# A change to a kernel

A Trainium2 kernel in raw Bass. Each change is traced through the code before it is run; then its result is given, and at the end why.

## The inputs

From the reference program:

~~~python
D_MODEL = 1024
BATCH = 1
SEQ = 512
DEPTH = 1
GDN_HEADS = 8
GDN_HEAD_DIM = 128
GDN_WIDTH = GDN_HEADS * GDN_HEAD_DIM
GDN_CHUNK = 64
CONV_K = 5
DIL_GROUPS = ((128, 1), (512, 4), (2048, 16))
DIL_N_GROUPS = 3
DIL_HEADS_PER_GROUP = 4
DIL_HEADS = DIL_N_GROUPS * DIL_HEADS_PER_GROUP
DIL_HEAD_DIM = 128
DIL_WIDTH = DIL_HEADS * DIL_HEAD_DIM
DIL_OUT_WIDTH = DIL_HEADS_PER_GROUP * DIL_HEAD_DIM
DIL_BLOCK = 64
REL_BUCKETS = 32
REL_MAX_DIST = 1024
D_FF = 4 * D_MODEL
EPS = 1e-6
NEG = -1e30
C_QA = 0
C_KA = C_QA + GDN_WIDTH
C_VA = C_KA + GDN_WIDTH
C_ZA = C_VA + GDN_WIDTH
C_AF = C_ZA + GDN_WIDTH
C_AB = C_AF + GDN_HEADS
C_BF = C_AB + GDN_HEADS
C_BB = C_BF + GDN_HEADS
C_QB = C_BB + GDN_HEADS
C_KB = C_QB + DIL_WIDTH
C_VB = C_KB + DIL_WIDTH
C_GA = C_VB + DIL_WIDTH
C_GB = C_GA + D_MODEL
IN_COLS = C_GB + D_MODEL
GRID_W = 64
HEAD_DIM = 64
RWKV_HEADS = 8
RWKV_WIDTH = RWKV_HEADS * HEAD_DIM
DECAY_RANK = 64
ICLR_RANK = 64
GATE_RANK = 128
NA_HEADS = 8
N_GROUPS = 4
def setup_inputs(seed=0):
    out = dict(first_inputs(seed))
    for name, value in second_inputs(seed + 1).items():
        if name != "x":
            out[name + "_2"] = value
    return out
def setup_inputs(seed=0):
    import zlib
    import numpy as np
    out = dict(_drawn_inputs(seed))
    spreads = {}
    factors = {'norm1_g_2': 5.305,
     'w_up_f_2': 3.574,
     'w_up_b_2': 3.596,
     'k_a_2': 2.777,
     'lnx_g_2': 64.0,
     'lnx_b_2': 64.0,
     'q_gain_2': 25.886,
     'k_gain_2': 27.119,
     'rpb_2': 31.662,
     'b_gate_2': 25.955,
     'norm2_g_2': 11.932,
     'b_router_group_2': 64.0,
     'b_router_expert_2': 28.2,
     'k_k_2': 7.341}
    for name, (base, spread) in spreads.items():
        noise = np.random.default_rng([zlib.crc32(name.encode()), seed]).standard_normal(out[name].shape)
        drawn = base * np.exp(spread * noise) if base else spread * noise
        out[name] = __import__('jax').numpy.asarray(drawn.astype(out[name].dtype))
    for name, factor in factors.items():
        out[name] = (out[name] * factor).astype(out[name].dtype)
    return out
~~~

## The kernel

This version passes the check below. Parts that the changes do not touch are left out, as marked.

~~~python
import math
from contextlib import ExitStack, contextmanager
from collections import namedtuple
import numpy as np
import concourse.bass as bass
from concourse import mybir
F32 = mybir.dt.float32
F32R = mybir.dt.float32r
ALU = mybir.AluOpType
ACT = mybir.ActivationFunctionType
AX = mybir.AxisListType.X
U32 = mybir.dt.uint32
ds = bass.ds
P = 128
T = 512
NT = T // P
D = 1024
KT = D // P
# ... lines 19 to 36 left out
NEXP, NGRP, DE = 32, 4, 256
# ... lines 38 to 92 left out
    return bass.AP(tensor=row.tensor, offset=row.offset, ap=[[0, parts], [1, width]])
# ... lines 94 to 98 left out
    def link(self, ins):
        self.n += 1
        ins.then_inc(self.sem, 1)
        self.eng.wait_ge(self.sem, self.n)
# ... lines 103 to 106 left out
class Phase:
    def __init__(self, nc, name, sems):
        self.nc, self.name, self.names = nc, name, sems
    def __enter__(self):
        self.ctx = ExitStack()
        self.ctx.__enter__()
        self.used = []
        self.s = namedtuple("Semaphores", self.names)(*[self.sem(n) for n in self.names.split()])
        return self
    def sem(self, name):
        self.used.append(self.nc.alloc_semaphore(name=f"{self.name}_{name}"))
        return self.used[-1]
    def sems(self, name, n):
        return [self.sem(f"{name}{i}") for i in range(n)]
    def sb(self, name, shape, dt=F32):
        return self.ctx.enter_context(self.nc.sbuf_tensor(f"{self.name}_{name}", shape, dt))
    def banks(self, n=8):
        return [self.ctx.enter_context(self.nc.psum_tensor(f"{self.name}_bank{i}", [P, 512], F32)) for i in range(n)]
    def block(self):
        return self.ctx.enter_context(self.nc.Block())
    def __exit__(self, *failed):
        if failed[0] is not None:
            return False
        self.ctx.__exit__(None, None, None)
        self.nc.clear_and_free_semaphores(self.used)
        self.nc.all_engine_barrier()
        return False
def norm_phase(nc, G, name, ln_row, first=None, add_row=None, rows_dram=None):
    with Phase(nc, name, "x_in ln_in const_in mean root h_ready turned rows_out chain") as ph:
# ... lines 136 to 139 left out
        bank = ph.banks()
        block = ph.block()
        rows = [r for r in (add_row, ln_row) if r is not None]
# ... lines 143 to 202 left out
def attention_phase(nc, G, w_in, rel_bias, hot, band, lines_dram):
    W9 = 9
    with Phase(nc, "att", "small line_mm lines_ready lines_out toep proj logits logits_taken "
# ... lines 206 to 220 left out
        bank = ph.banks()
# ... lines 222 to 228 left out
        def _(sp):
# ... lines 230 to 241 left out
            with sp.Fori(1, DHG) as i:
                for n in range(W9):
                    col = sp.snap(i * P + cols[n])
                    used = sp.snap(i * W9 + (n + 1 - W9))
# ... lines 246 to 248 left out
        def _(pe):
# ... lines 250 to 262 left out
            def turn(i, rho):
                pe.wait_ge(s.p_ready, i * SIG + (rho + 1))
                pe.wait_ge(s.pt_ready, i * SIG + (rho + 1))
                for j in range(6):
                    ins = pe.transpose(bank[5 + j // 4][:, (j % 4) * P:(j % 4 + 1) * P], L[:, rho, j * P:(j + 1) * P], G.c("ident"))
                ins.then_inc(s.turned, 1)
# ... lines 269 to 298 left out
        def _(act):
            act.sem_inc(s.copied, 3)
            act.sem_inc(s.pt_ready, 1)
            with act.Fori(0, DHG) as i:
# ... lines 303 to 318 left out
                def turn(rho):
                    act.wait_ge(s.turned, i * SIG + (rho + 1))
                    act.activation(PT[:, rho % 2, 0:512], bank[5][:, :], ACT.Copy)
                    act.activation(PT[:, rho % 2, 512:768], bank[6][:, 0:256], ACT.Copy).then_inc(s.pt_ready, 1)
# ... lines 323 to 376 left out
def invert_pe(pe, G, s, NTm, Tm, Wm, Xs, banks, i2, i14, meanwhile=None):
# ... lines 378 to 426 left out
def gdn_phase(nc, G, w_in, dt_row, alog_row, convw, norm_col):
    with Phase(nc, "gdn", "small ab abs_ sc1 sc2 sc3 gd cum cums sm_ready proj cb conv silu sq ssq rn qk kvt tok "
# ... lines 429 to 473 left out
        bank = ph.banks()
# ... lines 475 to 482 left out
        def _(sp):
# ... lines 484 to 490 left out
            with sp.Fori(1, GH) as i:
                for n in range(4):
                    col = sp.snap(i * P + cols[n])
                    used = sp.snap(i * 4 + (n + 1 - 4))
# ... lines 495 to 825 left out
def products(pe, bank, left, right, pairs, start=True, stop=True):
    for n, (l, r) in enumerate(pairs):
        pe.matmul(bank, left(0, l), right(0, r), start=(start and n == 0), stop=False)
        pe.matmul(bank, left(0, l), right(1, r), start=False, stop=False)
        ins = pe.matmul(bank, left(1, l), right(0, r), start=False, stop=(stop and n == len(pairs) - 1))
    return ins
def merge_phase(nc, G, name, w_a, w_b, wg_dram, cols, gate_bias=None):
    ka, kb = w_a.shape[0] // P, w_b.shape[0] // P
    with Phase(nc, name, "h_h h_l high low mm sig part mixed bias_in bias_h") as ph:
        s = ph.s
        a_ready, b_ready, g_ready = (ph.sems(n, 2) for n in ("a_ready", "b_ready", "g_ready"))
# ... lines 837 to 845 left out
        bank = ph.banks()
# ... lines 847 to 901 left out
        def _(act):
# ... lines 903 to 917 left out
            for k in range(KT):
                act.activation(hh[:, k, :], G.hT[:, k, :], ACT.Copy).then_inc(s.h_h, 1)
# ... lines 920 to 933 left out
        def _(dve):
            dve.sem_inc(s.mixed, 2)
            for k in range(KT):
                dve.wait_ge(s.h_h, k + 1)
                dve.tensor_tensor(hl[:, k, :], G.hT[:, k, :], hh[:, k, :], ALU.subtract).then_inc(s.h_l, 1)
            if gate_bias is not None:
                dve.wait_ge(s.bias_in, 16)
            with dve.Fori(0, KT // 2) as i:
                for j in range(2):
                    if gate_bias is not None:
                        dve.wait_ge(s.mixed, i * 2 + (j + 1))
                        dve.tensor_scalar(gbh[:, j:j + 1, :], gb[:, ds(i * 2 + j, 1), :], 1.0, None, ALU.mult).then_inc(s.bias_h, 1)
                for j in range(2):
# ... lines 947 to 950 left out
                    dve.tensor_tensor(G.mT[:, ds(i * 2 + j, 1), :], sg[:, j, 0:1, :], sg[:, j, 1:2, :], ALU.add).then_inc(s.mixed, 1)
def out_phase(nc, G, name, w_out, residual):
    with Phase(nc, name, "w_h w_l m_h m_l done") as ph:
        s = ph.s
        w_ready = ph.sems("w_ready", KT)
# ... lines 956 to 958 left out
        bank = ph.banks()
# ... lines 960 to 983 left out
        def _(pool):
            for k in range(KT):
                pool.wait_ge(s.w_h, k + 1)
                pool.tensor_tensor(ws[:, k, 1], wr[:, k, :], ws[:, k, 0], ALU.subtract).then_inc(s.w_l, 1)
        @block.vector
        def _(dve):
            for k in range(KT):
                dve.wait_ge(s.m_h, k + 1)
                dve.tensor_tensor(ms[:, k, 1], G.mT[:, k, :], ms[:, k, 0], ALU.subtract).then_inc(s.m_l, 1)
# ... lines 993 to 999 left out
def ffn_phase(nc, G, groups, view_up, view_down):
    with Phase(nc, "ff", "up_in down_in up_h up_l down_h down_l h_h h_l up relu square he_h he_l down added zero") as ph:
        s = ph.s
        wu = ph.sb("wu", [P, KT, DE])
        wd = ph.sb("wd", [P, 2, D])
        wus = ph.sb("wus", [P, 2, 2, KT, DE], F32R)
        wds = ph.sb("wds", [P, 2, 2, 2, D], F32R)
        he = ph.sb("he", [P, 2, T])
# ... lines 1008 to 1011 left out
        bank = ph.banks()
        block = ph.block()
        last = groups // 2 - 1
        @block.sync
        def _(sp):
            def load_up(g):
                sp.dma_start(wu[:], view_up(g)).then_inc(s.up_in, 16)
            def load_down(g):
                sp.dma_start(wd[:], view_down(g)).then_inc(s.down_in, 16)
# ... lines 1021 to 1034 left out
        def _(pool):
            def low_up(i, j):
                pool.wait_ge(s.up_h, i * 2 + (j + 1))
                pool.tensor_tensor(wus[:, j, 1], wu[:], wus[:, j, 0], ALU.subtract).then_inc(s.up_l, 1)
            def low_down(i, j):
                pool.wait_ge(s.down_h, i * 2 + (j + 1))
                pool.tensor_tensor(wds[:, j, 1], wd[:], wds[:, j, 0], ALU.subtract).then_inc(s.down_l, 1)
# ... lines 1042 to 1051 left out
        def _(pe):
# ... lines 1053 to 1061 left out
            def down(i, j):
                pe.wait_ge(s.down_l, i * 2 + (j + 1))
                pe.wait_ge(s.he_l, i * 2 + (j + 1))
                for o in range(8):
                    t, half = o // 2, o % 2
                    pe.wait_ge(s.added, (i * 2 + j) * 8 + (o + 1))
                    ins = products(pe, bank[4 + o % 4][:, :], lambda part, f: hes[:, j, part, f, t * P:(t + 1) * P],
                                   lambda part, f: wds[:, j, part, f, half * 512:(half + 1) * 512], [(0, 0), (1, 1)])
                    ins.then_inc(s.down, 1)
# ... lines 1071 to 1080 left out
        def _(act):
            act.sem_inc(s.relu, 4)
# ... lines 1083 to 1088 left out
            def high_down(i, j):
                act.wait_ge(s.down_in, i * 32 + (j * 16 + 16))
                if not (isinstance(i, int) and i == 0):
                    act.wait_ge(s.down, i * 16 + 8 * (j - 1))
                act.activation(wds[:, j, 0], wd[:], ACT.Copy).then_inc(s.down_h, 1)
            def units(i, j):
# ... lines 1095 to 1100 left out
                if not (isinstance(i, int) and i == 0):
                    act.wait_ge(s.down, i * 16 + 8 * (j - 1))
                act.activation(hes[:, j, 0], he[:], ACT.Copy).then_inc(s.he_h, 1)
            for k in range(KT):
                act.activation(hh[:, k, :], G.hT[:, k, :], ACT.Copy).then_inc(s.h_h, 1)
# ... lines 1106 to 1125 left out
        def _(dve):
            dve.sem_inc(s.added, 4)
            for k in range(KT):
                dve.wait_ge(s.h_h, k + 1)
                dve.tensor_tensor(hl[:, k, :], G.hT[:, k, :], hh[:, k, :], ALU.subtract).then_inc(s.h_l, 1)
            dve.memset(G.Y[:], 0.0).then_inc(s.zero, 1)
            dve.wait_ge(s.zero, 1)
            def hidden(i, j):
                for f in range(2):
                    dve.wait_ge(s.relu, (i * 2 + j) * 2 + (f + 1 + 4))
                    if f == 0 and not (isinstance(i, int) and i == 0 and j == 0):
                        dve.wait_ge(s.he_l, i * 2 + j)
                    dve.tensor_tensor(he[:, f, :], rl[:, f, :], rl[:, f, :], ALU.mult).then_inc(s.square, 1)
                dve.wait_ge(s.he_h, i * 2 + (j + 1))
                dve.tensor_tensor(hes[:, j, 1], he[:], hes[:, j, 0], ALU.subtract).then_inc(s.he_l, 1)
            def add(i, j):
                for o in range(8):
                    y = G.Y[:, o // 2, (o % 2) * 512:(o % 2 + 1) * 512]
                    dve.wait_ge(s.down, (i * 2 + j) * 8 + (o + 1))
# ... lines 1145 to 1148 left out
            hidden(0, 1)
            add(0, 0)
            hidden(1, 0)
            add(0, 1)
            with dve.Fori(1, last) as i:
                hidden(i, 1)
                add(i, 0)
                hidden(i + 1, 0)
                add(i, 1)
# ... lines 1158 to 1164 stand in the diff
        s = ph.s
        wr = ph.sb("wr", [P, KT, NR])
        br = ph.sb("br", [P, NR])
        lg = ph.sb("lg", [P, NT, NR])
        w4 = ph.sb("w4", [P, 4, NT, NGRP])
        w32 = ph.sb("w32", [P, 5, NT, NEXP])
        c1 = ph.sb("c1", [P, 10, NT])
# ... lines 1172 to 1182 stand in the diff
        def _(sp):
            sp.dma_start(wr[:], w_router.rearrange("(k p) c -> p k c", p=P)).then_inc(s.ins, 16)
            sp.dma_start(br[:], bcast_rows(b_router, 1, NR)).then_inc(s.ins, 16)
        @block.tensor
        def _(pe):
            pe.wait_ge(s.ins, 32)
            for t in range(NT):
                for k in range(KT):
                    ins = pe.matmul(bank[0][:, t * NR:(t + 1) * NR], G.hT[:, k, t * P:(t + 1) * P], wr[:, k, :],
# ... lines 1192 to 1194 left out
            for t in range(NT):
                for u in range(t + 1):
                    pe.matmul(bank[1][:, t * NEXP:(t + 1) * NEXP], G.c("lt" if u == t else "ones"), both[:, u, :],
                              start=(u == 0), stop=(u == t))
            for u in range(NT):
                ins = pe.matmul(bank[1][:, NT * NEXP:(NT + 1) * NEXP], G.c("ones"), both[:, u, :], start=(u == 0), stop=(u == NT - 1))
# ... lines 1201 to 1207 stand in the diff
        def _(act):
            act.wait_ge(s.dif, 1)
            act.activation(w4[:, 1], w4[:, 1], ACT.Exp).then_inc(s.e1, 1)
            act.wait_ge(s.dif, 2)
            act.activation(c1[:, 6], c1[:, 6], ACT.Exp).then_inc(s.e2, 1)
        @block.vector
        def _(dve):
            c = Chain(dve, s.chain)
            def wide(col, n):
                return col.unsqueeze(2).to_broadcast([P, NT, n])
            def first_max(x, n, value, mask, work):
                index = G.c("idx", 0, n).unsqueeze(1).to_broadcast([P, NT, n])
                c.link(dve.tensor_reduce(value, x, AX, ALU.max))
                c.link(dve.tensor_tensor(work, x, wide(value, n), ALU.is_equal))
# ... lines 1222 to 1227 stand in the diff
            g, e = lg[:, :, 0:NGRP], lg[:, :, NGRP:NR]
            first_max(g, NGRP, c1[:, 0], w4[:, 0], w4[:, 2])
            dve.tensor_tensor(w4[:, 1], g, wide(c1[:, 0], NGRP), ALU.subtract).then_inc(s.dif, 1)
            dve.wait_ge(s.e1, 1)
            c.link(dve.tensor_reduce(c1[:, 1], w4[:, 1], AX, ALU.add))
            c.link(dve.reciprocal(c1[:, 2], c1[:, 1]))
            em, el = w32[:, 0], w32[:, 1]
            for q in range(NGRP):
                ins = dve.tensor_scalar(em[:, :, 8 * q:8 * q + 8], w4[:, 0, :, q:q + 1].to_broadcast([P, NT, 8]), 1.0, None, ALU.mult)
# ... lines 1237 to 1244 left out
            dve.tensor_tensor(c1[:, 6], c1[:, 4], c1[:, 3], ALU.subtract).then_inc(s.dif, 1)
            dve.wait_ge(s.e2, 1)
            c.link(dve.tensor_scalar(c1[:, 7], c1[:, 6], 1.0, None, ALU.add))
            c.link(dve.reciprocal(c1[:, 7], c1[:, 7]))
            c.link(dve.tensor_tensor(weight[:, :, 0], c1[:, 7], c1[:, 2], ALU.mult))
            dve.tensor_tensor(weight[:, :, 1], weight[:, :, 0], c1[:, 6], ALU.mult)
            mk = (w32[:, 2], w32[:, 3])
            dve.tensor_tensor(both[:], mk[0], mk[1], ALU.add).then_inc(s.picked, 1)
# ... lines 1253 to 1264 stand in the diff
                sh = 1 << m
                c.link(dve.tensor_copy(ne[:, dst, 0:sh], ne[:, src, 0:sh]))
                c.link(dve.tensor_tensor(ne[:, dst, sh:NEXP], ne[:, src, sh:NEXP], ne[:, src, 0:NEXP - sh], ALU.add))
                src, dst = dst, src
# ... lines 1269 to 1455 stand in the diff
    with Phase(nc, "fin", "sum out chain") as ph:
        s = ph.s
        got = ph.sems("got", 2 * NT)
        yg = ph.sb("yg", [P, 2 * NT, D])
# ... lines 1460 to 1466 left out
        def _(dve):
            c = Chain(dve, s.chain)
            for m in range(2 * NT):
# ... lines 1470 to 1474 left out
                else:
                    ins.then_inc(s.sum, 1)
        @block.sync
        def _(sp):
            for t in range(NT):
                sp.wait_ge(s.sum, t + 1)
                sp.dma_start(out[0, t * P:(t + 1) * P, :], G.X[:, t, :]).then_inc(s.out, 16)
            sp.wait_ge(s.out, 16 * NT)
def grid_attention_phase(nc, G, w_in, rpb, gains, pad_dram):
    with Phase(nc, "na", "rpb_in zeroed padded pad_out toep small proj copied sqd ssq rn qk pn logits taken negmax expd "
               "p_ready turned pt out out_taken bias_ready chain achain") as ph:
        s = ph.s
        w_ready = ph.sems("w_ready", 3)
# ... lines 1488 to 1500 left out
        bank = ph.banks()
# ... lines 1502 to 1505 left out
        def _(sp):
# ... lines 1507 to 1514 left out
            for h in range(8):
                for half in range(2):
                    src = bass.AP(tensor=pad_dram.tensor, offset=pad_dram.offset + (h * 15 + 1 - half) * 127,
                                  ap=[[1, 64], [127, 14], [1, 64]])
                    sp.dma_start(bias[64 * half:64 * half + 64, h], src).then_inc(s.toep, 16)
            with sp.Fori(1, 4) as i:
                for n in range(3):
                    col = sp.snap(i * P + cols[n])
                    used = sp.snap(i * 3 + (n + 1 - 3))
                    sp.wait_ge(s.proj, used)
                    sp.dma_start(wr[:, n], wv[:, :, ds(col, P)]).then_inc(w_ready[n], 16)
        @block.tensor
        def _(pe):
            with pe.Fori(0, 4) as i:
# ... lines 1529 to 1550 left out
                def turn(m):
                    pe.wait_ge(s.p_ready, i * 8 + (m + 1))
                    pe.wait_ge(s.pt, i * 8 + (m + 1))
                    for n in range(NT):
                        ins = pe.transpose(bank[5 + 2 * (m % 2)][:, n * P:(n + 1) * P], L[:, m % 4, n * P:(n + 1) * P], G.c("ident"))
                    ins.then_inc(s.turned, 1)
# ... lines 1557 to 1576 left out
        def _(act):
            c = Chain(act, s.achain)
            act.sem_inc(s.copied, 3)
            act.sem_inc(s.pt, 2)
            with act.Fori(0, 4) as i:
# ... lines 1582 to 1598 left out
                def turn(m):
                    act.wait_ge(s.turned, i * 8 + (m + 1))
                    act.activation(PT[:, m % 2, :], bank[5 + 2 * (m % 2)][:, :], ACT.Copy).then_inc(s.pt, 1)
# ... lines 1602 to 1608 left out
        def _(dve):
            c = Chain(dve, s.chain)
            dve.sem_inc(s.taken, 4)
            dve.sem_inc(s.out_taken, 1)
# ... lines 1613 to 1619 left out
            with dve.Fori(0, 4) as i:
# ... lines 1621 to 1628 left out
                def masked(m):
                    e, t, r = m // 4, m % 4, m % 4
                    if m >= 4:
                        dve.wait_ge(s.turned, i * 8 + (m - 3))
# ... lines 1633 to 1654 left out
def rwkv_pre_phase(nc, G, w_in, A, lw, af, gg):
    HR = 64
    with Phase(nc, "rp", "proj cb shifted act_done up lw_added out_done ins chain") as ph:
        s = ph.s
        w_ready = ph.sems("w_ready", 3)
# ... lines 1660 to 1668 left out
        bank = ph.banks()
# ... lines 1670 to 1740 left out
def rwkv_phase(nc, G, w_in, A, lw, af, gg):
    HR = 64
    with Phase(nc, "rw", "small proj cb shifted lwp cum cs ex sc kkp sq ssq rn feat ft tok gram nt x xs yz tw "
# ... lines 1744 to 1768 left out
        bank = ph.banks()
# ... lines 1770 to 1785 left out
        def _(sp):
# ... lines 1787 to 1790 left out
            with sp.Fori(1, 4) as i:
                for n in range(3):
                    col = sp.snap(i * P + n * RW)
                    used = sp.snap(i * 3 + (n + 1 - 3))
# ... lines 1795 to 1799 left out
        def _(pe):
            with pe.Fori(0, 4) as i:
# ... lines 1802 to 1827 left out
                for m, (ty, e, d) in enumerate(grams):
                    if m < 8 and m >= 3:
                        pe.wait_ge(s.tok, i * 5 + (m - 2))
# ... lines 1831 to 1884 left out
        def _(act):
            c = Chain(act, s.achain)
            with act.Fori(0, 4) as i:
# ... lines 1888 to 1902 left out
                for m in range(5):
                    act.wait_ge(s.feat, i * 5 + (m + 1))
                    dst = tk[:, m // 2, m % 2] if m < 4 else vtok[:]
                    act.activation(dst, four(bank[3 + m]), ACT.Copy).then_inc(s.tok, 1)
# ... lines 1907 to 1919 left out
        def _(dve):
            c = Chain(dve, s.chain)
            dve.sem_inc(s.fin, 1)
# ... lines 1923 to 1928 left out
            with dve.Fori(0, 4) as i:
# ... lines 1930 to 1934 left out
                for d in range(2):
                    dve.tensor_scalar(lwp[:, d], lw[:, d, :, ds(i * P, P)], -DECAY, None, ALU.mult).then_inc(s.lwp, 1)
# ... lines 1937 to 1945 left out
                for d in range(2):
# ... lines 1947 to 1954 left out
                    dve.tensor_tensor(ms[:, 3, d, :], ms[:, 1, d, :], ms[:, 0, d, :], ALU.subtract).then_inc(s.cs, 1)
# ... lines 1956 to 2010 left out
                dve.tensor_tensor(G.oaT[:, ds(i, 1), :], ysb[:].unsqueeze(1), gg[:, ds(i, 1), :], ALU.mult).then_inc(s.fin, 1)
# ... lines 2012 to 2044 left out
@contextmanager
def branches(nc, G, n):
    with nc.sbuf_tensor(f"oaT{n}", [P, KT, T], F32) as G.oaT, nc.sbuf_tensor(f"obT{n}", [P, NT, T], F32) as G.obT:
        yield
def build(nc, A, out):
# ... lines 2050 to 2056 stand in the diff
        G.X = ctx.enter_context(nc.sbuf_tensor("X", [P, NT, D], F32))
        G.hT = ctx.enter_context(nc.sbuf_tensor("hT", [P, KT, T], F32))
        G.c = lambda n, a=0, b=None: G.const[:, CC[n][0] + a:CC[n][0] + (CC[n][1] if b is None else b)]
        G.eps = ctx.enter_context(nc.sbuf_tensor("eps", [P, 4], F32))
        G.Y = ctx.enter_context(nc.sbuf_tensor("Y", [P, NT, D], F32))
        G.mT = G.Y[:].rearrange("p t (a c) -> p (t a) c", a=2)
        norm_phase(nc, G, "n1", A.ln_mix_pre, (A.x, A.const))
# ... lines 2064 to 2073 left out
        w_in2 = A.w_in_2[0]
        with branches(nc, G, 2):
            grid_attention_phase(nc, G, w_in2, A.rpb[0], A.gains, pad_dram)
            with nc.sbuf_tensor("af", [P, 2, 4, T], F32) as af:
                lw = G.Y[:].rearrange("p t d -> p (t d)").rearrange("p (d n c) -> p d n c", d=2, n=NT)
                gg = G.oaT[:, NT:2 * NT]
                rwkv_pre_phase(nc, G, w_in2, A, lw, af, gg)
                rwkv_phase(nc, G, w_in2, A, lw, af, gg)
# ... lines 2082 to 2094 stand in the diff
def group_of(view, g):
    return view[g] if isinstance(g, int) else view[ds(g, 1)].rearrange("a p k c -> p (a k) c")
def kernel(**inputs):
    import concourse.bacc as _bacc
    from concourse import mybir as _mybir
# ... lines 2100 to 2113 left out
~~~

## The check

Each version is built for the chip and then run in the instruction-level simulator with its race detector on. The run must end, and the outputs must be finite and agree with the reference within bounds. A version can fail by a data race, a semaphore race, a deadlock, NaN or inf, wrong values, a read of memory that it has not written, or a refusal by the build. The simulator fills memory that was never written with NaN and refuses most reads of bytes that still belong to an earlier tile.

## Change 1, to the kernel above

~~~diff
--- before.py
+++ after.py
@@ -1158,7 +1158,10 @@
             hidden(last, 1)
             add(last, 0)
             add(last, 1)
-SLOTS = 40
+HALF = 64
+OVER = 16
+PAIRS = (NEXP + OVER) // 2
+MORE = 7
 def router_phase(nc, G, w_router, b_router, rows, expert, place, weight):
     NR = NGRP + NEXP
     with Phase(nc, "rt", "ins mm dif e1 e2 picked counted sel listed chain") as ph:
@@ -1172,11 +1175,17 @@
         both = ph.sb("both", [P, NT, NEXP])
         cnt = ph.sb("cnt", [P, NT, NEXP])
         ne = ph.sb("ne", [P, 6, NEXP])
-        pos = ph.sb("pos", [P, 6, 2, NT])
+        pos = ph.sb("pos", [P, 8, 2, NT])
+        steps = ph.sb("steps", [P, 2, MORE])
+        seven = ph.sb("seven", [P, NEXP, MORE])
+        seven2 = ph.sb("seven2", [P, 2 * NT, MORE])
         R1 = ph.sb("R1", [P, 2, NT, P])
-        S1 = ph.sb("S1", [P, 2, NT, SLOTS])
-        past = ph.sb("past", [P, SLOTS, NEXP])
-        es = ph.sb("es", [P, SLOTS])
+        S1 = ph.sb("S1", [P, 2, NT, PAIRS])
+        past = ph.sb("past", [P, OVER, NEXP])
+        es = ph.sb("es", [P, OVER])
+        twice = ph.sb("twice", [P, PAIRS])
+        S2 = ph.sb("S2", [P, 2 * NT, PAIRS])
+        odd = ph.sb("odd", [P, 2 * NT, PAIRS])
         bank = ph.banks(3)
         block = ph.block()
         @block.sync
@@ -1201,7 +1210,7 @@
             ins.then_inc(s.counted, 1)
             pe.wait_ge(s.sel, 1)
             for m in range(2 * NT):
-                ins = pe.matmul(bank[2][:, 0:SLOTS], R1[:, m // NT, m % NT, :], S1[:, m // NT, m % NT, :],
+                ins = pe.matmul(bank[2][:, 0:PAIRS], R1[:, m // NT, m % NT, :], S1[:, m // NT, m % NT, :],
                                 start=(m == 0), stop=(m == 2 * NT - 1))
             ins.then_inc(s.listed, 1)
         @block.scalar
@@ -1222,6 +1231,9 @@
                 c.link(dve.tensor_tensor(work, work, index, ALU.mult))
                 c.link(dve.tensor_reduce(c1[:, 9], work, AX, ALU.max))
                 c.link(dve.tensor_tensor(mask, work, wide(c1[:, 9], n), ALU.is_equal))
+            dve.tensor_scalar(steps[:, 0], G.c("iota", 0, MORE), float(HALF), float(HALF), ALU.mult, ALU.add)
+            dve.tensor_scalar(steps[:, 1], G.c("iota", 0, MORE), float(HALF), float(HALF + 1), ALU.mult, ALU.add)
+            c.link(dve.tensor_scalar(twice[:], G.c("iota", 0, PAIRS), 2.0, None, ALU.mult))
             dve.wait_ge(s.mm, 1)
             c.link(dve.tensor_tensor(lg[:], bank[0][:, 0:NT * NR].rearrange("p (t c) -> p t c", t=NT),
                                      br[:].unsqueeze(1).to_broadcast([P, NT, NR]), ALU.add))
@@ -1253,12 +1265,9 @@
             dve.wait_ge(s.counted, 1)
             c.link(dve.tensor_copy(cnt[:], bank[1][:, 0:NT * NEXP].rearrange("p (t e) -> p t e", t=NT)))
             c.link(dve.tensor_copy(ne[:, 0], bank[1][:, NT * NEXP:(NT + 1) * NEXP]))
-            def steps(out, x, first, n, spare):
-                c.link(dve.tensor_scalar(out, x, float(first), None, ALU.is_ge))
-                for m in range(1, n):
-                    c.link(dve.tensor_scalar(spare, x, float(first + P * m), None, ALU.is_ge))
-                    c.link(dve.tensor_tensor(out, out, spare, ALU.add))
-            steps(ne[:, 1], ne[:, 0], 1, NT, ne[:, 2])
+            c.link(dve.tensor_tensor(seven[:], ne[:, 0].unsqueeze(2).to_broadcast([P, NEXP, MORE]),
+                                     steps[:, 1].unsqueeze(1).to_broadcast([P, NEXP, MORE]), ALU.is_ge))
+            c.link(dve.tensor_reduce(ne[:, 1], seven[:], AX, ALU.add))
             c.link(dve.tensor_copy(ne[:, 3], ne[:, 1]))
             src, dst = 3, 4
             for m in range(5):
@@ -1269,187 +1278,212 @@
             last = ne[:, src]
             c.link(dve.tensor_tensor(ne[:, 5], last, ne[:, 1], ALU.subtract))
             for q in range(2):
-                for what, table in ((0, cnt[:]), (1, ne[:, 5].unsqueeze(1).to_broadcast([P, NT, NEXP]))):
+                for what, table in ((0, cnt[:]), (1, ne[:, 5].unsqueeze(1).to_broadcast([P, NT, NEXP])),
+                                    (6, G.c("iota", 0, NEXP).unsqueeze(1).to_broadcast([P, NT, NEXP]))):
                     c.link(dve.tensor_tensor(w32[:, 4], mk[q], table, ALU.mult))
                     c.link(dve.tensor_reduce(pos[:, what, q, :], w32[:, 4], AX, ALU.add))
-            steps(pos[:, 2], pos[:, 0], P, NT - 1, pos[:, 5])
-            c.link(dve.tensor_tensor(pos[:, 3], pos[:, 1], pos[:, 2], ALU.add))
-            c.link(dve.scalar_tensor_tensor(pos[:, 4], pos[:, 2], -float(P), pos[:, 0], ALU.mult, ALU.add))
-            c.link(dve.scalar_tensor_tensor(pos[:, 5], pos[:, 3], float(P), pos[:, 4], ALU.mult, ALU.add))
-            dve.tensor_copy(place[:].rearrange("p t q -> p q t"), pos[:, 5])
+            at = pos[:, 0].rearrange("p q t -> p (q t)")
+            c.link(dve.tensor_tensor(seven2[:], at.unsqueeze(2).to_broadcast([P, 2 * NT, MORE]),
+                                     steps[:, 0].unsqueeze(1).to_broadcast([P, 2 * NT, MORE]), ALU.is_ge))
+            c.link(dve.tensor_reduce(pos[:, 2].rearrange("p q t -> p (q t)"), seven2[:], AX, ALU.add))
+            c.link(dve.scalar_tensor_tensor(pos[:, 4], pos[:, 2], -float(HALF), pos[:, 0], ALU.mult, ALU.add))
+            c.link(dve.tensor_scalar(pos[:, 3], pos[:, 2], 1.0, None, ALU.is_ge))
+            c.link(dve.tensor_tensor(pos[:, 5], pos[:, 1], pos[:, 2], ALU.add))
+            c.link(dve.tensor_scalar(pos[:, 5], pos[:, 5], float(NEXP - 1), None, ALU.add))
+            c.link(dve.tensor_tensor(pos[:, 5], pos[:, 5], pos[:, 6], ALU.subtract))
+            c.link(dve.tensor_tensor(pos[:, 5], pos[:, 5], pos[:, 3], ALU.mult))
+            c.link(dve.tensor_tensor(pos[:, 5], pos[:, 5], pos[:, 6], ALU.add))
+            c.link(dve.scalar_tensor_tensor(pos[:, 3], pos[:, 5], float(HALF), pos[:, 4], ALU.mult, ALU.add))
+            dve.tensor_copy(place[:].rearrange("p t q -> p q t"), pos[:, 3])
+            c.link(dve.tensor_tensor(S2[:], pos[:, 5].rearrange("p q t -> p (q t)").unsqueeze(2).to_broadcast([P, 2 * NT, PAIRS]),
+                                     twice[:].unsqueeze(1).to_broadcast([P, 2 * NT, PAIRS]), ALU.subtract))
+            s1 = S1[:].rearrange("p q t c -> p (q t) c")
+            c.link(dve.tensor_scalar(odd[:], S2[:], 1.0, None, ALU.is_equal))
+            c.link(dve.tensor_scalar(s1, S2[:], 0.0, None, ALU.is_equal))
+            c.link(dve.tensor_tensor(s1, s1, odd[:], ALU.add))
+            c.link(dve.tensor_reduce(pos[:, 7].rearrange("p q t -> p (q t)"), odd[:], AX, ALU.add))
+            c.link(dve.scalar_tensor_tensor(pos[:, 4], pos[:, 7], float(HALF), pos[:, 4], ALU.mult, ALU.add))
             for q in range(2):
                 for t in range(NT):
-                    dve.tensor_scalar(R1[:, q, t, :], G.c("iota"), pos[:, 4, q, t:t + 1], G.c("tok", t, t + 1), ALU.is_equal, ALU.mult)
-                    ins = dve.tensor_scalar(S1[:, q, t, :], G.c("iota", 0, SLOTS), pos[:, 3, q, t:t + 1], None, ALU.is_equal)
+                    ins = dve.tensor_scalar(R1[:, q, t, :], G.c("iota"), pos[:, 4, q, t:t + 1], G.c("tok", t, t + 1), ALU.is_equal, ALU.mult)
             ins.then_inc(s.sel, 1)
-            c.link(dve.tensor_tensor(past[:], last.unsqueeze(1).to_broadcast([P, SLOTS, NEXP]),
-                                     G.c("iota", 0, SLOTS).unsqueeze(2).to_broadcast([P, SLOTS, NEXP]), ALU.is_le))
+            c.link(dve.tensor_tensor(past[:], last.unsqueeze(1).to_broadcast([P, OVER, NEXP]),
+                                     G.c("iota", 0, OVER).unsqueeze(2).to_broadcast([P, OVER, NEXP]), ALU.is_le))
             c.link(dve.tensor_reduce(es[:], past[:], AX, ALU.add))
-            c.link(dve.tensor_scalar(expert[:], es[:], float(NEXP - 1), None, ALU.min))
+            dve.tensor_scalar(expert[:, 0:OVER], es[:], float(NEXP - 1), None, ALU.min)
+            dve.tensor_scalar(expert[:, OVER:2 * OVER], es[:], float(NEXP), None, ALU.is_lt)
             dve.wait_ge(s.listed, 1)
-            dve.tensor_copy(rows[:], bank[2][:, 0:SLOTS])
+            dve.tensor_copy(rows[:], bank[2][:, 0:PAIRS])
 def moe_phase(nc, G, w_gate, w_up, w_down, rows, expert, rows_dram, y_dram):
-    with Phase(nc, "moe", "turned hg_in act_s hid turned2 heT gu down stored y0 y1") as ph:
+    with Phase(nc, "moe", "turned hg_in act_s hid turned2 heT gu down filled y0 y1") as ph:
         s = ph.s
-        gu_ready, dn_ready, h_in, y_out = (ph.sems(n, 2) for n in ("gu_ready", "dn_ready", "h_in", "y_out"))
-        wgu = ph.sb("wgu", [P, 2, KT, 2 * DE])
-        wd = ph.sb("wd", [P, 2, 2, D])
-        hg = ph.sb("hg", [P, 2, D])
-        hgT = ph.sb("hgT", [P, 2, KT, P])
-        sl = ph.sb("sl", [P, 2, DE])
-        he = ph.sb("he", [P, 2, DE])
-        heT = ph.sb("heT", [P, 2, 2, P])
-        yo = ph.sb("yo", [P, 2, D])
+        g_ready, u_ready, dn_ready = (ph.sems(n, 6) for n in ("g_ready", "u_ready", "dn_ready"))
+        h_in, y_out = (ph.sems(n, 2) for n in ("h_in", "y_out"))
+        wgu = ph.sb("wgu", [P, 3, 2, 2, KT * DE])
+        wd = ph.sb("wd", [P, 3, 2, 2, D])
         bank = ph.banks()
         block = ph.block()
-        HALF = SLOTS // 2
+        hT, Y = G.hT[:].rearrange("p k t -> p (k t)"), G.Y[:].rearrange("p t d -> p (t d)")
+        hg = hT[:, 0:2 * D].rearrange("p (j d) -> p j d", j=2)
+        sl, he = (hT[:, 2 * D + n * 2 * DE:2 * D + (n + 1) * 2 * DE].rearrange("p (j f) -> p j f", j=2) for n in range(2))
+        heT = hT[:, 2 * D + 4 * DE:2 * D + 6 * DE].rearrange("p (j f c) -> p j f c", j=2, f=2)
+        hgT = Y[:, 0:2 * D].rearrange("p (j k c) -> p j k c", j=2, k=KT)
+        yo = Y[:, 2 * D:4 * D].rearrange("p (j d) -> p j d", j=2)
+        pair_of = [q // 3 * 2 + q % 3 if q % 3 < 2 else NEXP // 2 + q // 3 for q in range(PAIRS)]
+        buf_of = [pair % 2 if pair < NEXP // 2 else 2 for pair in pair_of]
+        use_of = [sum(buf_of[r] == buf_of[q] for r in range(q)) for q in range(PAIRS)]
+        before = [max([r for r in range(q) if buf_of[r] == buf_of[q]], default=None) for q in range(PAIRS)]
         @block.sync
         def _(sp):
-            def load(slot, j, gu_used, dn_used):
-                e = sp.value_load(expert[0:1, ds(slot, 1)] if not isinstance(slot, int) else expert[0:1, slot:slot + 1],
-                                  min_val=0, max_val=NEXP - 1)
-                if gu_used is not None:
-                    sp.wait_ge(s.gu, gu_used)
-                sp.dma_start(wgu[:, j, :, 0:DE], one_of(w_gate, e)).then_inc(gu_ready[j], 16)
-                sp.dma_start(wgu[:, j, :, DE:2 * DE], one_of(w_up, e)).then_inc(gu_ready[j], 16)
-                if dn_used is not None:
-                    sp.wait_ge(s.down, dn_used)
-                sp.dma_start(wd[:, j], one_of(w_down, e)).then_inc(dn_ready[j], 16)
-            load(0, 0, None, None)
-            load(1, 1, None, None)
-            with sp.Fori(1, HALF) as i:
-                for j in range(2):
-                    load(sp.snap(i * 2 + j), j, sp.snap(i * 2 + (j - 1)), sp.snap(i * 4 + 2 * (j - 1)))
+            for q in range(PAIRS):
+                b, pair, was = buf_of[q], pair_of[q], before[q]
+                for e in range(2):
+                    if pair < NEXP // 2:
+                        views, skip = [w[2 * pair + e] for w in (w_gate, w_up, w_down)], {}
+                    else:
+                        slot = 2 * (pair - NEXP // 2) + e
+                        x = sp.value_load(expert[0:1, slot:slot + 1], min_val=0, max_val=NEXP - 1)
+                        used = sp.value_load(expert[0:1, OVER + slot:OVER + slot + 1], min_val=0, max_val=1)
+                        views = [w[ds(x, 1)].rearrange("a p k -> p (a k)") for w in (w_gate, w_up)]
+                        views.append(one_of(w_down, x))
+                        skip = dict(cond=used)
+                    if was is not None and e == 0:
+                        sp.wait_ge(s.gu, was + 1)
+                    if was is None and b == 2 and e == 0:
+                        sp.wait_ge(s.filled, 2)
+                    sp.dma_start(wgu[:, b, e, 0], views[0], **skip).then_inc(g_ready[2 * b + e], 16)
+                    sp.dma_start(wgu[:, b, e, 1], views[1], **skip).then_inc(u_ready[2 * b + e], 16)
+                    if was is not None and e == 0:
+                        sp.wait_ge(s.down, 2 * (was + 1))
+                    sp.dma_start(wd[:, b, e], views[2], **skip).then_inc(dn_ready[2 * b + e], 16)
         @block.gpsimd
         def _(pool):
-            for slot in range(SLOTS):
-                j = slot % 2
-                if slot >= 2:
-                    pool.wait_ge(s.turned, 2 * (slot - 1))
-                pool.indirect_dma_start(hg[:, j, :], None, rows_dram, bass.IndirectOffsetOnAxis(rows[:, slot:slot + 1], 0)
+            pool.memset(wgu[:, 2], 0.0).then_inc(s.filled, 1)
+            pool.memset(wd[:, 2], 0.0).then_inc(s.filled, 1)
+            for q in range(PAIRS):
+                j = q % 2
+                if q >= 2:
+                    pool.wait_ge(s.turned, 2 * (q - 1))
+                pool.indirect_dma_start(hg[:, j, :], None, rows_dram, bass.IndirectOffsetOnAxis(rows[:, pair_of[q]:pair_of[q] + 1], 0)
                                         ).then_inc(h_in[j], 16)
         @block.tensor
         def _(pe):
-            def turn(i, j):
-                pe.wait_ge(h_in[j], i * 16 + 16)
+            def turn(q):
+                j = q % 2
+                pe.wait_ge(h_in[j], q // 2 * 16 + 16)
                 for half in range(2):
-                    pe.wait_ge(s.act_s, (i * 2 + j) * 2 + half + 1)
+                    if q or half:
+                        pe.wait_ge(s.act_s, q * 2 + half - 1)
                     for k in range(4):
                         kk = 4 * half + k
                         ins = pe.transpose(bank[half][:, k * P:(k + 1) * P], hg[:, j].rearrange("p (c k) -> p k c", k=KT)[:, kk], G.c("ident"))
                     ins.then_inc(s.turned, 1)
-            def gate_up(i, j):
-                pe.wait_ge(gu_ready[j], i * 32 + 32)
-                pe.wait_ge(s.act_s, (i * 2 + j) * 2 + 4)
-                pe.wait_ge(s.hid, i * 2 + (j + 1))
+            def gate_up(q):
+                j, b = q % 2, buf_of[q]
+                for e in range(2):
+                    pe.wait_ge(g_ready[2 * b + e], 16 * use_of[q] + 16)
+                    pe.wait_ge(u_ready[2 * b + e], 16 * use_of[q] + 16)
+                pe.wait_ge(s.act_s, q * 2 + 2)
+                if q >= 2:
+                    pe.wait_ge(s.hid, q - 1)
+                w = wgu[:, b].rearrange("p e m (k f) -> p e k m f", k=KT)
                 for k in range(KT):
-                    ins = pe.matmul(bank[2 + j][:, :], hgT[:, j, k, :], wgu[:, j, k, :], start=(k == 0), stop=(k == KT - 1))
+                    for e in range(2):
+                        half = slice(e * HALF, (e + 1) * HALF)
+                        ins = pe.matmul(bank[2 + j][half, :], hgT[:, j, k, half], w[:, e, k], start=(k == 0), stop=(k == KT - 1))
                 ins.then_inc(s.gu, 1)
-            def turn_hidden(i, j):
-                pe.wait_ge(s.hid, i * 2 + (j + 3))
-                pe.wait_ge(s.heT, i * 2 + (j + 1))
+            def turn_hidden(q):
+                j = q % 2
+                pe.wait_ge(s.hid, q + 1)
+                if q:
+                    pe.wait_ge(s.heT, q)
                 for f in range(2):
                     ins = pe.transpose(bank[4][:, f * P:(f + 1) * P], he[:, j, f * P:(f + 1) * P], G.c("ident"))
                 ins.then_inc(s.turned2, 1)
-            def down(i, j):
-                pe.wait_ge(dn_ready[j], i * 16 + 16)
-                pe.wait_ge(s.heT, i * 2 + (j + 2))
+            def down(q):
+                j, b = q % 2, buf_of[q]
+                for e in range(2):
+                    pe.wait_ge(dn_ready[2 * b + e], 16 * use_of[q] + 16)
+                pe.wait_ge(s.heT, q + 1)
                 for half in range(2):
-                    pe.wait_ge(s.y0 if half == 0 else s.y1, i * 2 + (j + 1))
+                    if q:
+                        pe.wait_ge(s.y0 if half == 0 else s.y1, q)
                     for f in range(2):
-                        ins = pe.matmul(bank[5 + half][:, :], heT[:, j, f, :], wd[:, j, f, half * 512:(half + 1) * 512],
-                                        start=(f == 0), stop=(f == 1))
+                        for e in range(2):
+                            r = slice(e * HALF, (e + 1) * HALF)
+                            ins = pe.matmul(bank[5 + half][r, :], heT[:, j, f, r], wd[:, b, e, f, half * 512:(half + 1) * 512],
+                                            start=(f == 0), stop=(f == 1))
                     ins.then_inc(s.down, 1)
-            def body(i, more):
-                gate_up(i, 1)
-                turn_hidden(i, 0)
-                if more:
-                    turn(i + 1, 0)
-                down(i, 0)
-                if more:
-                    gate_up(i + 1, 0)
-                turn_hidden(i, 1)
-                if more:
-                    turn(i + 1, 1)
-                down(i, 1)
-            turn(0, 0)
-            gate_up(0, 0)
-            turn(0, 1)
-            with pe.Fori(0, HALF - 1) as i:
-                body(i, True)
-            body(HALF - 1, False)
+            turn(0)
+            gate_up(0)
+            turn(1)
+            for q in range(PAIRS):
+                if q + 1 < PAIRS:
+                    gate_up(q + 1)
+                turn_hidden(q)
+                if q + 2 < PAIRS:
+                    turn(q + 2)
+                down(q)
         @block.scalar
         def _(act):
-            act.sem_inc(s.act_s, 2)
-            act.sem_inc(s.y0, 1)
-            def rows_in(i, j):
+            def rows_in(q):
+                j = q % 2
                 for half in range(2):
-                    act.wait_ge(s.turned, (i * 2 + j) * 2 + (half + 1))
-                    if half == 0:
-                        act.wait_ge(s.gu, i * 2 + (j - 1)) if not (isinstance(i, int) and i == 0) else None
+                    act.wait_ge(s.turned, q * 2 + (half + 1))
+                    if half == 0 and q >= 2:
+                        act.wait_ge(s.gu, q - 1)
                     act.activation(hgT[:, j, 4 * half:4 * half + 4, :], four(bank[half]), ACT.Copy).then_inc(s.act_s, 1)
-            def silu(i, j):
-                act.wait_ge(s.gu, i * 2 + (j + 1))
+            def silu(q):
+                j = q % 2
+                act.wait_ge(s.gu, q + 1)
+                if q >= 2:
+                    act.wait_ge(s.hid, q - 1)
                 act.activation(sl[:, j, :], bank[2 + j][:, 0:DE], ACT.Silu).then_inc(s.hg_in, 1)
-            def take(i, j):
-                act.wait_ge(s.down, (i * 2 + j) * 2 + 1)
-                act.wait_ge(y_out[j], i * 16) if not (isinstance(i, int) and i == 0) else None
+            def take(q):
+                j = q % 2
+                act.wait_ge(s.down, q * 2 + 1)
+                if q >= 2:
+                    act.wait_ge(y_out[j], q // 2 * 16)
                 act.activation(yo[:, j, 0:512], bank[5][:, :], ACT.Copy).then_inc(s.y0, 1)
-                act.wait_ge(s.y0, i * 2 + (j + 2))
-                act.wait_ge(s.y1, i * 2 + (j + 2))
-                if isinstance(i, int):
-                    act.dma_start(y_dram[(2 * i + j) * P:(2 * i + j + 1) * P, :], yo[:, j, :]).then_inc(y_out[j], 16)
-                else:
-                    act.dma_start(y_dram[ds(act.snap(i * (2 * P) + j * P), P), :], yo[:, j, :]).then_inc(y_out[j], 16)
-            def body(i, more, first=False):
-                silu(i, 1)
-                if more:
-                    rows_in(i + 1, 0)
-                take(i, 0)
-                if more:
-                    silu(i + 1, 0)
-                    rows_in(i + 1, 1)
-                take(i, 1)
-            rows_in(0, 0)
-            silu(0, 0)
-            rows_in(0, 1)
-            body(0, True)
-            with act.Fori(1, HALF - 1) as i:
-                body(i, True)
-            body(HALF - 1, False)
+                act.wait_ge(s.y0, q + 1)
+                act.wait_ge(s.y1, q + 1)
+                act.dma_start(y_dram[pair_of[q] * P:(pair_of[q] + 1) * P, :], yo[:, j, :]).then_inc(y_out[j], 16)
+            rows_in(0)
+            silu(0)
+            rows_in(1)
+            for q in range(PAIRS):
+                if q + 1 < PAIRS:
+                    silu(q + 1)
+                if q + 2 < PAIRS:
+                    rows_in(q + 2)
+                take(q)
             for j in range(2):
-                act.wait_ge(y_out[j], 16 * HALF)
+                act.wait_ge(y_out[j], 16 * (PAIRS // 2))
         @block.vector
         def _(dve):
-            dve.sem_inc(s.hid, 2)
-            dve.sem_inc(s.heT, 1)
-            dve.sem_inc(s.y1, 1)
-            def hidden(i, j):
-                dve.wait_ge(s.hg_in, i * 2 + (j + 1))
-                if not (isinstance(i, int) and i == 0):
-                    dve.wait_ge(s.turned2, i * 2 + (j - 1))
+            def hidden(q):
+                j = q % 2
+                dve.wait_ge(s.hg_in, q + 1)
+                if q >= 2:
+                    dve.wait_ge(s.turned2, q - 1)
                 dve.tensor_tensor(he[:, j, :], sl[:, j, :], bank[2 + j][:, DE:2 * DE], ALU.mult).then_inc(s.hid, 1)
-            def take_hidden(i, j):
-                dve.wait_ge(s.turned2, i * 2 + (j + 1))
-                dve.tensor_copy(heT[:, j].rearrange("p f c -> p (f c)"), bank[4][:, 0:2 * P]).then_inc(s.heT, 1)
-            def take(i, j):
-                dve.wait_ge(s.down, (i * 2 + j) * 2 + 2)
-                if not (isinstance(i, int) and i == 0):
-                    dve.wait_ge(y_out[j], i * 16)
+            def take_hidden(q):
+                dve.wait_ge(s.turned2, q + 1)
+                if q >= 2:
+                    dve.wait_ge(s.down, 2 * (q - 1))
+                dve.tensor_copy(heT[:, q % 2].rearrange("p f c -> p (f c)"), bank[4][:, 0:2 * P]).then_inc(s.heT, 1)
+            def take(q):
+                j = q % 2
+                dve.wait_ge(s.down, q * 2 + 2)
+                if q >= 2:
+                    dve.wait_ge(y_out[j], q // 2 * 16)
                 dve.tensor_copy(yo[:, j, 512:D], bank[6][:, :]).then_inc(s.y1, 1)
-            def body(i, more):
-                hidden(i, 1)
-                take_hidden(i, 0)
-                take(i, 0)
-                if more:
-                    hidden(i + 1, 0)
-                take_hidden(i, 1)
-                take(i, 1)
-            hidden(0, 0)
-            body(0, True)
-            with dve.Fori(1, HALF - 1) as i:
-                body(i, True)
-            body(HALF - 1, False)
+            hidden(0)
+            for q in range(PAIRS):
+                if q + 1 < PAIRS:
+                    hidden(q + 1)
+                take_hidden(q)
+                take(q)
 def one_of(view, e):
     return view[ds(e, 1)].rearrange("a p k c -> p (a k) c")
 def final_phase(nc, G, place, weight, y_dram, out):
@@ -2050,7 +2084,7 @@
     lines_dram = nc.dram_tensor("bias_lines", (4, LINES * (LINE + 1)), F32, kind="Internal").ap()
     pad_dram = nc.dram_tensor("rpb_padded", (120, 127), F32, kind="Internal").ap()
     rows_dram = nc.dram_tensor("token_rows", (T, D), F32, kind="Internal").ap()
-    y_dram = nc.dram_tensor("expert_rows", (SLOTS * P, D), F32, kind="Internal").ap()
+    y_dram = nc.dram_tensor("expert_rows", (PAIRS * P, D), F32, kind="Internal").ap()
     with ExitStack() as ctx:
         G = Shared()
         G.const = ctx.enter_context(nc.sbuf_tensor("const", [P, NCONST], F32))
@@ -2082,13 +2116,13 @@
             merge_phase(nc, G, "m2", A.w_o_rwkv[0], A.w_o_na[0], w_in2, (N_GA, N_GB), A.gate_bias)
         out_phase(nc, G, "o2", A.w_out_2[0], True)
         norm_phase(nc, G, "n4", A.norm2_g, rows_dram=rows_dram)
-        rows = ctx.enter_context(nc.sbuf_tensor("rows", [P, SLOTS], U32))
-        expert = ctx.enter_context(nc.sbuf_tensor("expert", [P, SLOTS], U32))
+        rows = ctx.enter_context(nc.sbuf_tensor("rows", [P, PAIRS], U32))
+        expert = ctx.enter_context(nc.sbuf_tensor("expert", [P, 2 * OVER], U32))
         place = ctx.enter_context(nc.sbuf_tensor("place", [P, NT, 2], U32))
         weight = ctx.enter_context(nc.sbuf_tensor("weight", [P, NT, 2], F32))
         router_phase(nc, G, A.w_router, A.b_router, rows, expert, place, weight)
-        wge = A.w_gate_e[0].rearrange("e (p k) f -> e p k f", p=P)
-        wue = A.w_up_e[0].rearrange("e (p k) f -> e p k f", p=P)
+        wge = A.w_gate_e[0].rearrange("e (p k) f -> e p (k f)", p=P)
+        wue = A.w_up_e[0].rearrange("e (p k) f -> e p (k f)", p=P)
         wde = A.w_down_e[0].rearrange("e (f p) d -> e p f d", p=P)
         moe_phase(nc, G, wge, wue, wde, rows, expert, rows_dram, y_dram)
         final_phase(nc, G, place, weight, y_dram, out)
~~~

### Trace

1. The hunks, in order.
- Constants: `SLOTS` goes; `HALF` 64, `OVER` 16, `PAIRS` 24, `MORE` 7.
- Router buffers: `pos` grows to 8 rows; `steps`, `seven`, `seven2`, `twice`, `S2`, `odd` are new; `S1`, `past`, `es` change shape.
- The listing matmul writes `bank[2][:, 0:24]`.
- Three DVE writes of `steps` and `twice` stand before the wait on `s.mm`.
- Overflow counts come from one compare against `steps[:, 1]` and a reduce.
- Slot, `place`, `S1`, `R1` and `expert` arithmetic is rewritten.
- `moe_phase`: `wgu` [P,3,2,2,2048], `wd` [P,3,2,2,1024]; work buffers alias `G.hT` and `G.Y`; loops unrolled; semaphore pre-increments removed; `s.filled` and DMAs with `cond`; 64-partition matmuls.
- `y_dram` becomes 24×128 rows.
- `rows` [P,24], `expert` [P,32], flat weight views.

2. SBUF space in `moe_phase`, bytes per partition. `wgu` 3·2·2·2048·4 = 98304; `wd` 3·2·2·1024·4 = 49152; `X`, `hT`, `Y` 16384 each = 49152. Sum 196608. `eps`, `rows`, `expert`, `place`, `weight` add 16+96+128+32+32 = 304, giving 196912. The Trainium skill, "SBUF — State Buffer", gives about 208 KiB usable, which leaves about 15,900 bytes for `const`. `NCONST` is left out, so the total cannot be closed; it fits if `const` has under about 4000 columns.

3. Same-engine order in the router. `steps[:, 0]` and `steps[:, 1]` carry no increment; the next instruction, the `twice` write, is linked. The Trainium skill, "VectorE: DVE Perf Modes", warns that consecutive DVE instructions are unsafe for read-after-write, and states that a semaphore or an intervening instruction removes it. The queue is in order and many links follow before `seven` reads `steps`. The unlinked `place` copy reads `pos[:, 3]`, which nothing rewrites afterwards. The two `expert` writes go to disjoint columns and are read after the phase barrier. `S1` is linked before the `R1` loop whose last instruction increments `s.sel`. Each name is written before its first read.

4. Routing arithmetic. An expert with n ≥ 1 tokens gets `ne[:, 1]` = count of thresholds 65, 129, …, 449 met, which is ceil(n/64) − 1. A token at position 70 of expert 5 with exclusive prefix 2: `pos2` = 1, `pos4` = 6, slot = (2+1+31−5)·1+5 = 34, place = 34·64+6 = 2182. Pair 17, even half: row 17·128+6 = 2182 in `y_dram`, matching. A token at position 10 of expert 5 has slot 5, `S2` = 1 at column 2, so `odd` lifts `pos4` to 74; place 330 = 2·128+74. Do 16 overflow slots suffice? The sum of n is 1024, and an expert with n ≥ 1 needs at most (n−1)/64 overflow slots (an empty one needs none), so the total is below 16. `es` counts experts whose inclusive prefix is ≤ the slot index, the owner of that slot; 32 marks it unused. `iota` is read to width 32, under the old 40.

5. The schedule tables. `pair_of` runs 0, 1, 16, 2, 3, 17, …, 14, 15, 23; `buf_of` runs 0, 1, 2 repeating; `before[q]` = q−3, `use_of[q]` = q//3. For q = 3, SP waits `s.gu` ≥ 1 and `s.down` ≥ 2, the completions of `gate_up(0)` and `down(0)`. For q = 23 it waits 21 and 42; PE waits 128 on semaphores 4 and 5, eight DMAs each. Every ready semaphore has one DMA in flight, since the reload follows the consumer that waited for the previous count. The `e == 1` loads sit behind the same SP waits. The memsets of buffer 2 are ordered before its first DMA by `sp.wait_ge(s.filled, 2)`, and PE follows through the ready semaphores.

6. Cycle check. PE `gate_up(3)` comes before `turn_hidden(2)` and after `down(1)`, so SP's waits at q = 3 are met. ACT `take(q)` waits `s.y1` ≥ q+1; DVE's order is `hidden(q+1)`, `take_hidden(q)`, `take(q)`, and `silu(q+1)` precedes `take(q)` on ACT. `rows_in(q+2)` needs `turn(q+2)`, which precedes `down(q)` on PE. Final counts: `y_out[j]` 12·16 = 192. No cycle is formed.

7. The removed pre-increments. `gate_up`: old 2q+4 against offset 2, new 2q+2; `hid` q+1 → q−1; `turn_hidden` q+3 → q+1, `heT` q+1 → q; `down` `heT` q+2 → q+1, `y0`/`y1` q+1 → q. In `turn`, the old wait was `(i * 2 + j) * 2 + half + 1` with offset 2, real count 2q+half−1, equal to the new `q * 2 + half - 1`. Is `bank[half]` free? It was last read by increment number 2(q−1)+half+1 = 2q+half−1 of `s.act_s`. For q = 1: half 0 waits 1, half 1 waits 2; for q = 0, half 1 waits 0. The counts agree.

8. Buffer reuse. `hg[j]`: Pool waits `s.turned` ≥ 2(q−1), both halves of `turn(q-2)`. `hgT[j]`: `s.gu` ≥ q−1. `sl[j]`, `bank[2 + j]`: `s.hid` ≥ q−1, which also covers the Silu read through `s.hg_in`. ACT and DVE reads of `bank[2 + j]` are ordered by `s.hg_in` ≥ q+1. `heT`: `s.down` ≥ 2(q−1). `yo[j]`: at q = 2 `y_out[0]` ≥ 16, at q = 23 `y_out[1]` ≥ 176. The aliases take columns 0–2048, 2048–2560, 2560–3072, 3072–3584 of `hT` and 0–2048, 2048–4096 of `Y`, disjoint and in bounds; earlier users end at the phase barrier. The printed `final_phase` lines use `G.X` and `yg`.

9. The split matmuls. `bank[2 + j][0:64]` and `[64:128]` hold two groups in different quadrants; the Trainium skill, "PSUM — Partial Sum Buffer", states that such groups are independent and that column tiles may share a bank. Both use all 128 rows. The moving operand `w[:, e, k]` is [P, 2, 256] with step 2048: 512 columns, gate first, then up, as Silu and the multiply expect. Weight row p·8+k matches the `(c k)` split of `hg`. Output start 64 is a legal tile position.

10. Skipped loads. Unused overflow slots have `cond` = 0, and at least slot 15 is unused on every input. PE still waits for the full 16 on `g_ready`. The Trainium skill does not say how a skipped DMA treats its increment, nor how many registers 32 `value_load` calls on SP hold. The data is defined either way: zeros or older weights, giving finite rows that `place` never names.

11. Weighing. The printed lines show no certain fault: routing, waits, banks and aliases close. Open and possible only: a refusal for space, registers or the `cond` form, then a hang from a skipped increment. The riskiest new access is the matmul read of `wgu[:, 2]` after a skipped load, closed by the memsets with `sp.wait_ge(s.filled, 2)`. The forecast is that it passes.

Verdict before the run: it passes the check (chance of passing: 66 in 100).

### Result

The version passed the check. It also gave the right result on a Trainium2 chip.

## Why change 1 passed

A near version read memory that it had not written, or went out of bounds:

~~~text
RuntimeError: Attempt to read data for sbuf tensor moe_wgu (id: 182) accessed memory that's potentially conflicting with
  - o2_ws (line 122, 
~~~

From that version to this one:

~~~diff
--- before.py
+++ after.py
@@ -1316,5 +1316,5 @@
             dve.tensor_copy(rows[:], bank[2][:, 0:PAIRS])
 def moe_phase(nc, G, w_gate, w_up, w_down, rows, expert, rows_dram, y_dram):
-    with Phase(nc, "moe", "turned hg_in act_s hid turned2 heT gu down stored y0 y1") as ph:
+    with Phase(nc, "moe", "turned hg_in act_s hid turned2 heT gu down filled y0 y1") as ph:
         s = ph.s
         g_ready, u_ready, dn_ready = (ph.sems(n, 6) for n in ("g_ready", "u_ready", "dn_ready"))
@@ -1350,4 +1350,6 @@
                     if was is not None and e == 0:
                         sp.wait_ge(s.gu, was + 1)
+                    if was is None and b == 2 and e == 0:
+                        sp.wait_ge(s.filled, 2)
                     sp.dma_start(wgu[:, b, e, 0], views[0], **skip).then_inc(g_ready[2 * b + e], 16)
                     sp.dma_start(wgu[:, b, e, 1], views[1], **skip).then_inc(u_ready[2 * b + e], 16)
@@ -1357,4 +1359,6 @@
         @block.gpsimd
         def _(pool):
+            pool.memset(wgu[:, 2], 0.0).then_inc(s.filled, 1)
+            pool.memset(wd[:, 2], 0.0).then_inc(s.filled, 1)
             for q in range(PAIRS):
                 j = q % 2
~~~

The weakest place is buffer 2 of `wgu` and `wd`, which serves the overflow pairs. Its loads carry `skip = dict(cond=used)`, and a slot with `used` = 0 writes nothing. The 1024 assignments need at most (n−1)/64 overflow slots per non-empty expert, under 16 in total, so slot 15 is skipped on every input. `gate_up` and `down` still read `wgu[:, b]` and `wd[:, b, e]` for both halves of every pair.

The code closes this with `pool.memset(wgu[:, 2], 0.0)` and `pool.memset(wd[:, 2], 0.0)`: the bytes are written under their own names first. `sp.wait_ge(s.filled, 2)` puts both memsets before the first load into buffer 2, and TensorE reads only after the ready semaphores of loads issued behind that wait.

The near version lacked these lines. Its message names `moe_wgu` as read while conflicting with `o2_ws`, a tile of the earlier `out_phase`. The rule is the simulator's, stated in the check: it refuses most reads of bytes that still belong to an earlier tile. The message names no instruction; the reader is likely the `gate_up` matmul at q = 2, with slot 0 or 1 unused. The near version on a chip: not run.

The trace in hindsight. Steps 5, 10 and 11 decided it: they named the read of `wgu[:, 2]` after a skipped load and closed it with the memsets and `sp.wait_ge(s.filled, 2)`. One sentence of step 4 is false as written: `iota` is not read only to width 32, since the `R1` write reads `G.c("iota")` over 128 columns, as it did before the change; this does not touch the verdict. Step 2 rested on the left-out `NCONST`, and step 8 on the partly printed `final_phase`. Step 10 left the increment of a skipped DMA and the registers of 32 `value_load` calls open. The result settles these: the build accepted the space, the registers and the `cond` form, and the run ended although slot 15 is always skipped, so the ready counts are reached after a skip, on the chip as well.

To carry over. When a change makes a load conditional while its consumer still reads the buffer every time, check that the buffer is written under its own name before the first read, and that this fill is ordered before the first load into it, here by a semaphore.
